# A change to a kernel

A Trainium2 kernel in raw Bass. Each change is traced through the code before it is run; then its result is given, and at the end why.

## The inputs

From the reference program:

~~~python
D_MODEL = 1024
BATCH = 1
SEQ = 512
DEPTH = 2
N_MIXERS = 2
N_A = (DEPTH + 1) // 2
N_B = DEPTH // 2
HG_EXPAND = 128
HG_HEADS = D_MODEL // 128
HG_FDIM = HG_HEADS * HG_EXPAND
HG_VDIM = D_MODEL // HG_HEADS
HG_CHUNK = 64
FOX_HEAD_DIM = 64
FOX_HEADS = D_MODEL // FOX_HEAD_DIM
FOX_BLOCK = 128
D_FF = 4 * D_MODEL
N_MOD = 6
EPS = 1e-6
kernel_name = "hybrid_hgrn2_fox_adaln_block"
_drawn_inputs = setup_inputs
def setup_inputs(seed: int = 0) -> dict:
    key = jax.random.key(seed)
    ks = jax.random.split(key, 20)
    D, F = D_MODEL, HG_FDIM
    nrm = jax.random.normal
    return {
        "x": nrm(ks[0], (BATCH, SEQ, D), jnp.float32),
        "c": nrm(ks[1], (BATCH, D), jnp.float32),
        "w_mod": nrm(ks[2], (DEPTH, D, N_MOD * D), jnp.float32) * (0.5 * D ** -0.5),
        "b_mod": nrm(ks[3], (DEPTH, N_MOD * D), jnp.float32) * 0.02,
        "norm1_w": 1.0 + 0.05 * nrm(ks[4], (DEPTH, D), jnp.float32),
        "norm2_w": 1.0 + 0.05 * nrm(ks[5], (DEPTH, D), jnp.float32),
        "hg_w_in": nrm(ks[6], (N_A, D, 2 * F + 2 * D), jnp.float32) * D ** -0.5,
        "hg_w_out": nrm(ks[7], (N_A, D, D), jnp.float32) * D ** -0.5,
        "hg_lb": 0.5 * nrm(ks[8], (DEPTH + 1, F), jnp.float32),
        "hg_gn_w": 1.0 + 0.05 * nrm(ks[9], (N_A, HG_VDIM), jnp.float32),
        "fox_w_in": nrm(ks[10], (N_B, D, 4 * D + FOX_HEADS), jnp.float32) * D ** -0.5,
        "fox_b_f": jax.random.uniform(ks[11], (N_B, FOX_HEADS), jnp.float32, 1.0, 4.0),
        "fox_qn_w": 1.0 + 0.05 * nrm(ks[12], (N_B, FOX_HEAD_DIM), jnp.float32),
        "fox_kn_w": 1.0 + 0.05 * nrm(ks[13], (N_B, FOX_HEAD_DIM), jnp.float32),
        "fox_w_out": nrm(ks[14], (N_B, D, D), jnp.float32) * D ** -0.5,
        "mlp_w1": nrm(ks[15], (DEPTH, D, D_FF), jnp.float32) * D ** -0.5,
        "mlp_w2": nrm(ks[16], (DEPTH, D_FF, D), jnp.float32) * D_FF ** -0.5,
        "final_w": 1.0 + 0.05 * nrm(ks[17], (D,), jnp.float32),
    }
def setup_inputs(seed=0):
    import zlib
    import numpy as np
    out = dict(_drawn_inputs(seed))
    spreads = {}
    factors = {'norm1_w': 3.949,
     'hg_lb': 8.0,
     'hg_gn_w': 4.854,
     'fox_qn_w': 21.494,
     'fox_kn_w': 8.0,
     'norm2_w': 4.5}
    for name, (base, spread) in spreads.items():
        noise = np.random.default_rng([zlib.crc32(name.encode()), seed]).standard_normal(out[name].shape)
        drawn = base * np.exp(spread * noise) if base else spread * noise
        out[name] = __import__('jax').numpy.asarray(drawn.astype(out[name].dtype))
    for name, factor in factors.items():
        out[name] = (out[name] * factor).astype(out[name].dtype)
    return out
~~~

## The kernel

This version passes the check below. Parts that the changes do not touch are left out, as marked.

~~~python
import numpy as np
import concourse.bass as bass
import concourse.mybir as mybir
from concourse.alu_op_type import AluOpType as ALU
from contextlib import ExitStack
F32 = mybir.dt.float32
F32R = mybir.dt.float32r
BF16 = mybir.dt.bfloat16
U8 = mybir.dt.uint8
ACT = mybir.ActivationFunctionType
AX = mybir.AxisListType
P = 128
T = 512
TT = T // P
D = 1024
KT = D // P
# ... lines 17 to 22 left out
GW = D // GROUPS
# ... lines 24 to 28 left out
C_N1, C_N2, C_FIN, C_LB, C_GN, C_QN, C_KN, C_BF, C_BMOD = 0, 16, 32, 40, 64, 65, 66, 67, 68
C_C = C_BMOD + 96
C_ALL = C_C + 8
SH1, SC1, G1, SH2, SC2, G2 = (8 * i for i in range(6))
MASKED = 8
# ... lines 34 to 39 stand in the diff
    with keep:
        def sem(name):
            return keep.enter_context(nc.semaphore(name))
        def sb(name, shape, dt, ctx=keep):
            return ctx.enter_context(nc.sbuf_tensor(name, shape, dt))
# ... lines 45 to 48 left out
        par = sb("par", [P, C_ALL], F32)
# ... lines 50 to 55 left out
        ident = sb("ident", [P, P], F32)
# ... lines 57 to 60 left out
        rst = sb("rst", [P, 64], F32)
        den = sb("den", [P, 64], F32)
        meand = sb("meand", [P, 2], F32)
        scr = [sb(f"scr{i}", [P, T], F32) for i in range(2)]
# ... lines 65 to 115 left out
        banks = keep.enter_context(nc.psum_tensor("bank03", [P, 4 * T], F32))
        c_bank = banks[:, 0:2 * T]
        ps = [banks[:, T * i:T * i + T] for i in range(4)]
        ps += [keep.enter_context(nc.psum_tensor(f"bank{i}", [P, T], F32)) for i in range(4, 8)]
# ... lines 120 to 137 left out
        x_sq, x_upd = sem("x_sq"), sem("x_upd")
        x_acc = sem("x_acc")
        pe_half = sem("pe_half")
        n_sum, n_var, n_rst, n_bc = (sem(n) for n in ("n_sum", "n_var", "n_rst", "n_bc"))
# ... lines 142 to 155 left out
        fss = sem("fss")
        f_gate = sem("f_gate")
        f_var, f_rst, f_nrm, f_tr, f_te, f_lo = (
            sem(n) for n in ("f_var", "f_rst", "f_nrm", "f_tr", "f_te", "f_lo"))
        s_pe, s_ns, s_p, s_n, s_tr, s_pt, s_pv, s_o = (
# ... lines 161 to 166 stand in the diff
        UPD_AT = [0, 12, 20, 30, 42, 50]
        SQ_AT = {1: 0, 2: 12, 3: 22, 4: 34}
        ADD_AT = {1: 0, 2: 9, 3: 16, 4: 25}
        SUMS_BANK = {1: (0, 6), 2: (2, 3), 3: (0, 6), 4: (2, 3)}
        SPREAD_BANK = {1: (4, 5), 2: (2, 3), 3: (4, 5), 4: (2, 3)}
        def from_w_out(n):
            return n in (1, 3)
        def part(th):
            return slice(TH * th, TH * th + TH)
        def norm_at(n, th):
            return 2 * n + th
        def h_at(n, th, k):
            return KT + 2 * KT * (n - 1) + KT * th + k + 1
        def squares_at(n, th):
            return SQ_AT[n] + ((8, 12) if from_w_out(n) else (8, 10))[th]
        def adds_at(n, th):
            return ADD_AT[n] + ((6, 9) if from_w_out(n) else (6, 7))[th]
        def t_buf(th, k):
            i = (KT * th + k) % 4
            return scr[i // 2][:, part(i % 2)]
# ... lines 187 to 217 left out
        V, S, G, PE = nc.vector, nc.scalar, nc.gpsimd, nc.tensor
# ... lines 219 to 222 left out
        def cols(t, i):
            return t[:, P * i:P * (i + 1)]
# ... lines 225 to 238 left out
        def _(sp):
            sp.dma_start(par[:, :], params).then_inc(par_in, 16)
            for i in range(4):
                sp.dma_start(x[:, 2 * i:2 * i + 2, :], x_t[:, 2 * i:2 * i + 2, :]).then_inc(x_in[i], 16)
            def first_rows(m):
                sp.dma_start(modf[:, m, :], mod_rows[m]).then_inc(modf_in[m], 16)
            def weight(quad, j):
                sp.dma_start(raw[:, j, :], stream[bass.ds(quad * 4 + j, 1)].rearrange("b p n -> (b p) n")
                             ).then_inc(raw_in[j], 16)
            def modulation(m, s):
                sp.wait_ge(mod_used, m - 1)
                sp.dma_start(mring[:, s, :], mod_rows[bass.ds(m + 16, 1)].rearrange("b p n -> (b p) n")
# ... lines 251 to 258 left out
            for j in range(4):
                sp.wait_ge(w_lo, j + 1)
                weight(1, j)
                if j < 2:
                    sp.dma_start(mring[:, j, :], mod_rows[16 + j]).then_inc(mod_in[j], 16)
                else:
                    modulation(j, j % 2)
            def both(first, end, ahead):
                with sp.Fori(first, end) as q:
                    for j in range(4):
                        sp.wait_ge(w_lo, (q - 1) * 4 + j + 1)
                        weight(q, j)
                        modulation((q - ahead) * 4 + j, j % 2)
            def alone(first, end):
                with sp.Fori(first, end) as q:
                    for j in range(4):
                        sp.wait_ge(w_lo, (q - 1) * 4 + j + 1)
                        weight(q, j)
            both(2, 9, 1)
            alone(9, 11)
# ... lines 279 to 288 stand in the diff
            def hi_ahead(quad, j):
                act.wait_ge(pe_blk, quad * 4 + j + 1)
                act.wait_ge(raw_in[j], quad * 16 + 32)
                S.activation(whi[:, j, :], raw[:, j, :], ACT.Copy).then_inc(w_hi, 1)
            def upper(n, th, first, end, h, shift):
                for k in range(first, end):
                    act.wait_ge(h_t, h_at(n, th, k))
                    S.activation(h[0][:, k, part(th)], t_buf(th, k), ACT.Identity,
                                 bias=mod[:, shift + k:shift + k + 1]).then_inc(h_hi, 1)
            def upper_32(n, first, end, h, shift):
                for k in range(first, end):
                    at = KT + POOL_LOWS * (n // 2) + k + 1
                    act.wait_ge(h_t, h_at(n, 0, k))
                    S.activation(t_buf(0, k), t_buf(0, k), ACT.Identity,
                                 bias=mod[:, shift + k:shift + k + 1]).then_inc(h_32, 1)
                    act.wait_ge(h_32, at)
                    S.activation(h[0][:, k, part(0)], t_buf(0, k), ACT.Copy).then_inc(h_hi, 1)
            def square(n, upd, i, add, t, cols_, dst):
                act.wait_ge(x_upd, upd)
                act.wait_ge(x_acc, add)
                S.activation(dst[:, cols_], x[:, t, cols_], ACT.Square).then_inc(x_sq, 1)
            def square_half(n, th, t):
# ... lines 311 to 313 left out
                square(n, upd, 0, add, t, part(th), sqb)
            act.wait_ge(par_in, 16)
            S.activation(csil[:, :], par[:, C_C:C_C + KT], ACT.Silu).then_inc(cact, 1)
            act.wait_ge(lb_mx, 1)
            S.activation(lbc[:, 24:48], lbc[:, 0:24], ACT.Exp).then_inc(lb_ex, 1)
            for i in range(4):
# ... lines 320 to 322 left out
                S.activation(scr[i % 2][:, :], x[:, 2 * i, :], ACT.Square).then_inc(sq0, 1)
                if i in (1, 2):
                    act.wait_ge(c_bc, 1)
                    S.activation(cb[:, T * (i - 1):T * i], ps[i - 1][:, :], ACT.Copy).then_inc(cb_in, 1)
            def first_hi(j):
                act.wait_ge(raw_in[j], 16)
                S.activation(whi[:, j, :], raw[:, j, :], ACT.Copy).then_inc(w_hi, 1)
            def upper_0(k):
# ... lines 331 to 336 left out
                S.activation(scr[k % 2][:, :], xn[:, k, :], ACT.Identity, scale=gain[:, k:k + 1],
                             bias=mod[:, SH1 + k:SH1 + k + 1]).then_inc(h_32, 1)
                act.wait_ge(h_32, k + 1)
                S.activation(h0[0][:, k, :], scr[k % 2][:, :], ACT.Copy).then_inc(h_hi, 1)
# ... lines 341 to 345 left out
            for k in range(1, KT):
                if k >= SCALES:
                    m = KT + k
                    act.wait_ge(scale_mul, k - SCALES + 1)
                    S.activation(modf[:, m, :], modf[:, m, :], ACT.Copy,
                                 accum_out=mod[:, m:m + 1]).then_inc(scale_sum, 1)
                upper_0(k)
            def odd_columns(g, j):
                act.wait_ge(qup, 18 * g + j + 1)
                S.activation(qx[:, j, :, P:QX],
                             second_halves(hq[:, j, :], 1).rearrange("p (t b) o -> p t (b o)", t=TT), ACT.Copy
                             ).then_inc(q_odd, 1)
            def hg_dense(s, b):
# ... lines 359 to 366 left out
                if b < 2:
                    S.activation(hgate[:, j, :], ps[6 + j][:, :], ACT.Silu).then_inc(ev_g, 1)
                elif b < 4:
                    if g:
                        act.wait_ge(lvl, 18 * s + 2)
                    S.activation(qx[:, j, :, 0:P], ps[4 + j][:, :].rearrange("p (t q) -> p t q", q=P), ACT.Silu).then_inc(ev_q, 1)
                elif b < 6:
                    S.activation(hf[:, at, :], ps[6 + j][:, :], ACT.Sigmoid)
                    S.activation(hk[:, at, :], ps[6 + j][:, :], ACT.Sigmoid, scale=-1.0).then_inc(ev_f, 1)
                elif b == 7:
                    for i in range(2):
                        S.activation(hv[:, 2 * i:2 * i + 2, GW * (g % 2):GW * (g % 2) + GW],
                                     ps[(4 if g else 2) + i][:, :].rearrange("p (t v) -> p t v", v=GW), ACT.Copy).then_inc(ev_v, 1)
# ... lines 380 to 385 left out
            def hg_core(s, slot):
                p0 = 2 * (s % 2)
                if slot == SPLITS - 1:
                    for j in range(GH):
                        act.wait_ge(lvl, 18 * s + 16 + 2)
                        S.activation(hf[:, p0 + j, :], level_bank(j)[:, :], ACT.Copy)
                        S.activation(hk[:, p0 + j, 256:512], ps[1][:, 256 * j:256 * j + 256], ACT.Copy).then_inc(off, 1)
                elif slot == SPLITS:
                    for j in range(GH):
                        act.wait_ge(o_pe, 2 * s + j + 1)
                        S.activation(hk[:, p0 + j, :], ps[3 - j][:, :], ACT.Square)
                        S.activation(hq[:, j, :], ps[3 - j][:, :], ACT.Copy).then_inc(o_ev, 1)
                elif slot == SPLITS + 2:
                    for j in range(GH):
                        act.wait_ge(y_t, 2 * s + j + 1)
                        S.activation(y0[0][:, 2 * s + j, :], scr[j][:, :], ACT.Copy).then_inc(y_hi, 1)
# ... lines 402 to 408 left out
            def turnover(n, q0, h, shift):
# ... lines 410 to 424 left out
                if from_w_out(n):
# ... lines 426 to 433 left out
                    upper_32(n, 4, POOL_LOWS, h, shift)
                    square_half(n, 1, 7)
                    upper(n, 0, POOL_LOWS, KT, h, shift)
                    hi_ahead(q0, 3)
                    upper(n, 1, 0, KT, h, shift)
# ... lines 439 to 446 stand in the diff
                    hi_ahead(q0, 1)
                    upper(n, 0, 0, 3, h, shift)
                    hi_ahead(q0, 2)
                    upper(n, 0, 3, 6, h, shift)
                    square_half(n, 1, 7)
# ... lines 452 to 454 left out
            def mlp(layer, a, h, shift):
                base = layer * LAYER_QUADS + Q_MLP
                for half in range(2):
                    with act.Fori(0, 4) as q:
                        for j in range(4):
# ... lines 460 to 463 left out
                            S.activation(scr[j % 2][:, :], ps[j][:, :], ACT.Relu).then_inc(ff_r, 1)
                            hi_ahead(q + base + 8 * half, j)
                            act.wait_ge(ff_sq, ff_n + 1)
                            S.activation(tile(a[0], q * 4 + j), scr[j % 2][:, :], ACT.Copy).then_inc(ff_hi, 1)
                    if layer == 0 and half:
                        act.wait_ge(wf_in, 16)
                        S.activation(wfs[0][:, :], wf[:, :], ACT.Copy).then_inc(f_w, 1)
# ... lines 471 to 481 left out
            def fox_evict(s, b):
                n = 4 * L + 6 + 8 * s + b
                g = s + 1
                what, j, bank = dense_of(s, b)
                act.wait_ge(pe_blk, n + 1)
                if what == "g":
                    S.activation(gs[:, j, :], ps[bank + j][:, :], ACT.Copy).then_inc(fx_g, 1)
                elif what in "qk" and j:
                    w = "qk".index(what)
                    for i in range(2):
# ... lines 492 to 496 left out
                        S.activation((sqb, acc)[i][:, :], ps[bank + i][:, :], ACT.Square)
                        S.activation(qkt[w][:, 2 * i:2 * i + 2, :],
                                     ps[bank + i][:, :].rearrange("p (t v) -> p t v", v=GW),
                                     ACT.Copy).then_inc(fx_q, 1)
                elif what == "v" and j:
                    for i in range(2):
                        S.activation(vt[:, 2 * i:2 * i + 2, GW * (g % 2):GW * (g % 2) + GW],
                                     ps[bank + i][:, :].rearrange("p (t v) -> p t v", v=GW), ACT.Copy).then_inc(fx_v, 1)
# ... lines 505 to 507 left out
            def exponents(s, u):
# ... lines 509 to 512 left out
                S.activation(prob[:, u % 2, 0:n], scr[u % 2][:, 0:n], ACT.Exp, scale=-1.0,
                             bias=small[:, c:c + 1], accum_out=den[:, c:c + 1]).then_inc(s_p, 1)
            def gates(s):
                act.wait_ge(fx_g, 2 * s + 2)
                S.activation(gs[:, :, :], gs[:, :, :], ACT.Sigmoid).then_inc(f_gate, 1)
            def turned_out(s, f, w):
                act.wait_ge(f_tr, turns_done(s, f, w))
                S.activation(qk_hi[w][:, f, :], ps[turn_bank(s, f, w)][:, :], ACT.Copy,
                             scale=(qkw[:, 0:1], par[:, C_KN:C_KN + 1])[w]).then_inc(f_te, 1)
            def y_upper(s):
                for f in range(2):
                    act.wait_ge(fy_t, 2 * s + f + 1)
                    S.activation(y1[0][:, 2 * s + f, :], (acc, sqb)[f][:, :], ACT.Copy).then_inc(fy_hi, 1)
# ... lines 526 to 529 left out
            S.activation(gs[:, 0, :], ps[0][:, :], ACT.Abs, bias=par[:, C_BF:C_BF + 1]).then_inc(ac, 1)
            act.wait_ge(ac, 1)
            S.activation(gs[:, 0, :], gs[:, 0, :], ACT.Exp, scale=-1.0).then_inc(ac, 1)
            act.wait_ge(ac, 2)
            S.activation(gs[:, 0, :], gs[:, 0, :], ACT.Ln, bias=1.0).then_inc(f_ln, 1)
# ... lines 535 to 570 left out
        def _(pool):
            G.memset(ident[:, :], 0.0).then_inc(gp, 1)
            G.memset(mhalf[:, :], -0.5).then_inc(gp, 1)
# ... lines 574 to 579 left out
            G.tensor_copy(identb[:, :], ident[:, :]).then_inc(gp, 1)
            G.memset(causal[:, :], 0.0).then_inc(gp, 1)
# ... lines 582 to 585 left out
            G.memset(dots[:, 0:1], 0.0).then_inc(consts, 1)
            at_gp = [6]
            def mask(lv):
# ... lines 589 to 594 left out
                G.memset(v[:, :, 1, :], 1.0).then_inc(gp, 1)
# ... lines 596 to 599 left out
                G.affine_select(out=v[:, :, 1, :], in_=v[:, :, 1, :], compare_op=ALU.is_gt, fill=0.0,
                                base=m, pattern=[[2 * m, nb], [0, m]], channel_multiplier=-1).then_inc(gp, 1)
                pool.wait_ge(gp, n + 3)
                G.tensor_copy(masks[:, lv, :], mtmp[:, :]).then_inc(gp, 1)
# ... lines 604 to 606 left out
            def lo(quad_plus, j):
                pool.wait_ge(w_hi, quad_plus * 4 + j + 1)
                G.tensor_tensor(wlo[:, j, :], raw[:, j, :], whi[:, j, :].bitcast(F32), ALU.subtract).then_inc(w_lo, 1)
            def root(ready, ready_at, n, done, at=0):
                pool.wait_ge(ready, ready_at)
                G.tensor_tensor(rst[:, at:at + n], ssq[:, at:at + n], mhalf[:, 0:n], ALU.pow).then_inc(done, 1)
            pool.wait_ge(n_var, 1)
            for i in (0, 2):
                ins = G.tensor_tensor(rst[:, i:i + 2], ssq[:, i:i + 2], mhalf[:, 0:2], ALU.pow)
# ... lines 616 to 620 left out
            for k in range(SCALES, KT):
                pool.wait_ge(modf_in[KT + k], 16)
                G.tensor_tensor(modf[:, KT + k, :], modf[:, KT + k, :], cb[:, :], ALU.mult).then_inc(scale_mul, 1)
# ... lines 624 to 626 left out
            G.memset(mtmp[:, 0:1], 0.0).then_inc(masked, 1)
            for s in range(GROUPS):
                p0 = 2 * (s % 2)
                for slot in range(len(ENDS[s])):
                    if slot < SPLITS - 1:
                        lv, m = slot + 1, 1 << slot
                        shape = [P, T // (2 * m), m]
                        for j in range(GH):
# ... lines 635 to 638 left out
                            G.tensor_tensor(kv[:, :, 0, :], kv[:, :, 0, :], tv[:, :, 1, 0:1].broadcast_to(shape),
                                            ALU.mult).then_inc(kup if last else kread, 1)
                            if not last:
                                pool.wait_ge(kread, 14 * s + 2 * slot + j + 1)
                                pool.wait_ge(qup, 18 * s + 2 * lv + j + 1)
                                G.tensor_tensor(tv[:, :, 0, 0], tv[:, :, 0, 0], tv[:, :, 1, 0],
                                                ALU.mult).then_inc(kup, 1)
                    if slot == SPLITS + 1:
                        root(g_var, s + 1, 4 * GH, g_rst)
            def half_root(n, th):
                root(n_var, norm_at(n, th), 2, n_rst, 2 * th)
            def lower_tokens(n, h):
                for k in range(POOL_LOWS):
                    pool.wait_ge(h_hi, h_at(n, 0, k))
                    G.tensor_tensor(h[1][:, k, part(0)], t_buf(0, k), h[0][:, k, part(0)].bitcast(F32),
# ... lines 654 to 660 left out
                for w in range(2):
                    for i in range(2):
                        root(f_var, 4 * s + 2 * w + i + 1, 8, f_rst, 16 * w + 8 * i)
            half_root(3, 0)
            lower_tokens(3, h3)
# ... lines 666 to 671 stand in the diff
                pe.wait_ge(w_hi, quad * 4 + j + 1)
                pe.wait_ge(w_lo, quad * 4 + j + 1)
            def product(out, w, k, hh, first, last):
                wh, wl = whi[:, w, P * k:P * k + P], wlo[:, w, P * k:P * k + P]
                PE.matmul(out, wh, hh[0], start=first, stop=False)
                PE.matmul(out, wh, hh[1], start=False, stop=False)
                return PE.matmul(out, wl, hh[0], start=False, stop=last)
            def feature_block(quad, j, bank, h, k0=0, first=True, last=True):
                split(quad, j)
                for k in range(KT):
                    mm = product(ps[bank][:, :], j, k, [h[0][:, k0 + k, :], h[1][:, k0 + k, :]],
                                 first and k == 0, last and k == KT - 1)
                mm.then_inc(pe_blk, 1)
            def half_block(quad, j, out, h, th, k0=0, first=True, last=True, between=None):
                if th == 0:
                    split(quad, j)
                for k in range(KT):
                    mm = product(out[:, part(th)], j, k, [h[0][:, k0 + k, part(th)], h[1][:, k0 + k, part(th)]],
                                 first and k == 0, last and k == KT - 1)
                    if between is not None and k in between:
                        between[k]()
                return mm
            def spread_c():
                pe.wait_ge(cact, 1)
                for k in range(KT):
                    mm = PE.transpose(cols(ps[k // 4], k % 4), csil[:, k:k + 1].broadcast_to([P, P]), ident[:, :])
                mm.then_inc(c_bc, 1)
            def norm_0():
                sums = NORM0_BANKS[0]
                for i in range(4):
                    pe.wait_ge(add0, i + 1)
                    for t in range(TT):
                        mm = PE.matmul(sums[:, t:t + 1], cols((sqb, acc)[i % 2], t), meand[:, 0:1],
                                       start=i == 0 and t == 0, stop=i == 3, skip_group_check=True)
                    mm.then_inc(sq0_used if i < 3 else n_sum, 1)
            def spread_0():
                pe.wait_ge(n_rst, 1)
                for t in range(TT):
# ... lines 710 to 721 stand in the diff
                mm.then_inc(n_sum, 1)
            def spread(n, th):
                bank = ps[SPREAD_BANK[n][th]]
                pe.wait_ge(n_rst, norm_at(n, th))
                if from_w_out(n) and th == 0:
                    pe.wait_ge(x_upd, UPD_AT[3 * (n > 2)] + 9)
                for i in range(2):
                    mm = PE.transpose(cols(bank, i), rst[:, 2 * th + i:2 * th + i + 1].broadcast_to([P, P]), ident[:, :])
                mm.then_inc(n_bc, 1)
# ... lines 731 to 734 left out
            def half_feature(n, half, bank, h, between=None):
                if half == 0:
                    split(n // 4, n % 4)
                for k in range(4 * half, 4 * half + 4):
                    mm = product(ps[bank][:, :], n % 4, k, [h[0][:, k, :], h[1][:, k, :]], k == 0, k == KT - 1)
                    if between is not None and k == 4 * half + 1:
                        between()
                if half:
                    mm.then_inc(pe_blk, 1)
            def quarter_token(n, quarter, bank, h, between=None):
# ... lines 745 to 747 left out
                for k in (2 * quarter, 2 * quarter + 1):
                    w0 = slice(GW * (k % 4), GW * (k % 4) + GW)
                    for t in range(TT):
                        o = ps[bank + t // 2][:, GW * (t % 2):GW * (t % 2) + GW]
                        hh, hl = cols(h[0][:, k, :], t), cols(h[1][:, k, :], t)
                        PE.matmul(o, hh, whi[:, j, w0], start=k == 0 and t % 2 == 0, stop=False, skip_group_check=True)
                        PE.matmul(o, hl, whi[:, j, w0], start=False, stop=False, skip_group_check=True)
                        mm = PE.matmul(o, hh, wlo[:, j, w0], start=False, stop=k == KT - 1, skip_group_check=True)
                    if between is not None and k == 2 * quarter:
                        between()
# ... lines 758 to 860 left out
            def w_out(quad, y, y_done, upd0, n):
# ... lines 862 to 868 left out
                for j in range(4):
                    pe.wait_ge(x_upd, upd0 + j + 1)
                    between = {0: {5: lambda: sums(n, 0)}, 1: {2: lambda: spread(n, 0)}}.get(j)
                    half_block(quad + 1, j, ps[4 + j], y, 1, between=between).then_inc(pe_blk, 1)
# ... lines 873 to 885 left out
            def mlp(layer, h, a, n):
                base = layer * LAYER_QUADS + Q_MLP
                for half in range(2):
                    first = 0
                    if half == 0:
                        for th in range(2):
                            for pair in range(2):
                                for k in range(KT):
                                    if pair == 0:
                                        pe.wait_ge(h_lo, h_at(n, th, k))
                                    for j in (2 * pair, 2 * pair + 1):
                                        if th == 0 and k == 0:
                                            split(base, j)
                                        mm = product(ps[j][:, part(th)], j, k, [h[0][:, k, part(th)], h[1][:, k, part(th)]],
# ... lines 900 to 902 left out
                                    if th == 0 and k == (5, 3)[pair]:
                                        (sums, spread)[pair](n, 1)
# ... lines 905 to 914 left out
                                pe.wait_ge(ff_lo, 32 * layer + 16 * half + KT * (j + 1))
                            feature_block(q + base + 8 * half + 4, j, 4 + j // 2, a, k0=KT * (j % 2),
                                          first=j % 2 == 0, last=j % 2 == 1)
                quad, n = base + 15, 2 * layer + 2
                for th in range(2):
# ... lines 920 to 925 stand in the diff
                            mm.then_inc(pe_blk, 1)
                        elif j % 2:
                            mm.then_inc(pe_half, 1)
            w_out(Q_OUT, y0, (y_lo, KT), 0, 1)
            mlp(0, h1, a0, 1)
            L = LAYER_QUADS
            def fox_half(s, i, between=None):
                b, half = i // 2, i % 2
                n, g = 4 * L + 6 + 8 * s + b, s + 1
                what, j, bank = dense_of(s, b)
# ... lines 936 to 950 left out
                if what == "g":
                    half_feature(n, half, bank + j, h2, between)
                else:
                    quarter_token(n, 2 * j + half, bank, h2, between)
            def turn(s, f, w):
                bank = ps[turn_bank(s, f, w)]
# ... lines 957 to 969 left out
                for t in range(TT):
                    mm = PE.transpose(cols(bank, t), cols(qkt[w][:, t, :], f), ident[:, :])
                mm.then_inc(f_tr, 1)
            def scores(s, pair):
# ... lines 974 to 980 left out
                for m, (q, k) in enumerate(((qk_hi[0], qk_hi[1]), (qk_hi[0], qk_lo[1]), (qk_lo[0], qk_hi[1]))):
                    for b in range(2):
                        head = slice(DH * b, DH * b + DH)
                        PE.matmul(ps[3 * b][:, 0:n], q[head, f, P * i:P * i + P], k[head, f, 0:n],
                                  start=m == 0, stop=False, skip_group_check=True)
                for b in range(2):
                    PE.matmul(ps[3 * b][:, n - P:n], identb[:, :], causal[:, :],
# ... lines 988 to 998 left out
            def values(s, pair):
# ... lines 1000 to 1007 left out
                for t in range(i + 1):
                    for b in range(2):
                        v0 = GW * (s % 2) + DH * (2 * f + b)
                        mm = PE.matmul(ps[2][DH * b:DH * b + DH, P * i:P * i + P], vt[:, t, v0:v0 + DH],
                                       cols(pT[:, b, :], t), start=t == 0, stop=t == i, skip_group_check=True)
                mm.then_inc(s_pv, 1)
            def token_half(n, bank, th, k):
# ... lines 1015 to 1018 left out
                for t in (2 * th, 2 * th + 1):
                    o = ps[bank + th][:, GW * (t % 2):GW * (t % 2) + GW]
                    hh, hl = cols(h2[0][:, k, :], t), cols(h2[1][:, k, :], t)
                    PE.matmul(o, hh, whi[:, j, w0], start=k == 0 and t % 2 == 0, stop=False, skip_group_check=True)
                    PE.matmul(o, hl, whi[:, j, w0], start=False, stop=False, skip_group_check=True)
                    mm = PE.matmul(o, hh, wlo[:, j, w0], start=False, stop=k == KT - 1, skip_group_check=True)
# ... lines 1025 to 1027 left out
            for th in range(2):
                for k in range(KT):
                    pe.wait_ge(h_lo, h_at(2, th, k))
                    token_half(4 * L, 4, th, k)
                    wh, wl = cols(wfs[0], k), cols(wfs[1], k)
                    PE.matmul(ps[0][:, part(th)], wh, h2[0][:, k, part(th)], start=k == 0, stop=False)
                    PE.matmul(ps[0][:, part(th)], wh, h2[1][:, k, part(th)], start=False, stop=False)
                    mm = PE.matmul(ps[0][:, part(th)], wl, h2[0][:, k, part(th)], start=False, stop=k == KT - 1)
                    if th == 0 and k == 3:
                        sums(2, 1)
# ... lines 1038 to 1050 left out
            for s in range(GROUPS):
                for u in range(UNITS):
# ... lines 1053 to 1056 left out
                    between = None
                    if turn_of(s, u):
                        def between():
                            turn(*turn_of(s, u))
                    if s == u == 0:
                        fox_half(0, 0, between)
                    transposes(s, u)
                    for i in FHALVES[s][u] if s or u else ():
                        fox_half(s, i, between)
# ... lines 1066 to 1069 left out
                            pe.wait_ge(fx_g, 2 * GROUPS)
                        w_out_begin(L + Q_OUT, y1, done, done + FPIECES[u])
                        done += FPIECES[u]
                    if u % 2:
                        values(s, u // 2)
# ... lines 1075 to 1082 stand in the diff
            def link(ins):
                chain[0] += 1
                ins.then_inc(dv, 1)
                dve.wait_ge(dv, chain[0])
            def eps_var(bank_cols, n, at=0):
                return V.tensor_scalar(ssq[:, at:at + n], bank_cols, EPS, None, ALU.add)
            def normed_0(k):
                return V.tensor_tensor(xn[:, k, :], x[:, k, :], NORM0_BANKS[1][:, :], ALU.mult)
            def lower_0(k):
                dve.wait_ge(h_hi, k + 1)
                V.tensor_tensor(h0[1][:, k, :], scr[k % 2][:, :], h0[0][:, k, :].bitcast(F32),
                                ALU.subtract).then_inc(h_lo, 1)
            def variance(n, th):
                dve.wait_ge(n_sum, norm_at(n, th))
                eps_var(ps[SUMS_BANK[n][th]][:, 0:2], 2, 2 * th).then_inc(n_var, 1)
            def scaled_tokens(n, th, first, end):
                if first == 0:
                    dve.wait_ge(n_bc, norm_at(n, th))
                for k in range(first, end):
                    if KT * th + k >= 4:
                        dve.wait_ge(h_lo, h_at(n, th, k) - 4)
                    V.scalar_tensor_tensor(out=t_buf(th, k), in0=x[:, k, part(th)],
                                           scalar=gain[:, KT * n + k:KT * n + k + 1],
                                           in1=ps[SPREAD_BANK[n][th]][:, 0:TH], op0=ALU.mult, op1=ALU.mult).then_inc(h_t, 1)
# ... lines 1107 to 1109 left out
            def lower_tokens(n, th, first, end, h, shift):
                for k in range(first, end):
                    dve.wait_ge(h_hi, h_at(n, th, k))
                    V.scalar_tensor_tensor(out=h[1][:, k, part(th)], in0=t_buf(th, k),
                                           scalar=mod[:, shift + k:shift + k + 1],
                                           in1=h[0][:, k, part(th)].bitcast(F32), op0=ALU.add,
                                           op1=ALU.subtract).then_inc(h_lo, 1)
            def modulation(mq, j):
# ... lines 1118 to 1121 left out
                V.tensor_tensor_reduce(out=mring[:, s, :], in0=mring[:, s, :], in1=cb[:, :], scale=1.0, scalar=0.0,
                                       op0=ALU.mult, op1=ALU.add, accum_out=dots[:, j:j + 1]).then_inc(mod_used, 1)
# ... lines 1124 to 1131 left out
            def add_bias(lo_, hi_):
                link(V.tensor_tensor(mod[:, lo_:hi_], mod[:, lo_:hi_], par[:, C_BMOD + lo_:C_BMOD + hi_], ALU.add))
            def gains(i, norm_col, scale_col):
                link(V.scalar_tensor_tensor(out=gain[:, KT * i:KT * i + KT], in0=mod[:, scale_col:scale_col + KT],
                                            scalar=1.0, in1=par[:, norm_col:norm_col + KT],
                                            op0=ALU.add, op1=ALU.mult))
# ... lines 1138 to 1141 left out
            lb = [par[:, C_LB + KT * i:C_LB + KT * i + KT] for i in range(3)]
# ... lines 1143 to 1147 left out
            V.tensor_scalar(qkw[:, :], par[:, C_QN:C_QN + 1], DH ** -0.5, None, ALU.mult)
# ... lines 1149 to 1155 left out
            for i in range(4):
# ... lines 1157 to 1162 left out
                V.tensor_tensor(b, b, scr[i % 2][:, :], ALU.add).then_inc(add0, 1)
# ... lines 1164 to 1178 left out
            dve.wait_ge(n_bc, 1)
# ... lines 1180 to 1197 left out
            def hg_dense(s, b):
                n, g, j = 6 + 8 * s + b, s + 1, b % 2
                if b in (4, 5):
# ... lines 1201 to 1205 left out
                    V.tensor_scalar(hk[:, at, :], hk[:, at, :], lbc[:, 8 + c:9 + c], None, ALU.mult).then_inc(kf, 1)
                    dve.wait_ge(ev_q, 2 * g + j + 1)
                    dve.wait_ge(kf, 2 * g + j + 1)
                    V.tensor_tensor(hq[:, j, :].rearrange("p (t q) -> p t q", q=P), qx[:, j, :, 0:P],
                                    hf[:, at, :].rearrange("p (t q) -> p t q", q=P), ALU.mult).then_inc(qup, 1)
# ... lines 1211 to 1218 left out
            def hg_core(s, slot):
                p0 = 2 * (s % 2)
                lv, m = slot + 1, 1 << slot
                for j in range(GH):
                    q, f = hq[:, j, :], hf[:, p0 + j, :]
                    if slot < SPLITS - 1:
# ... lines 1225 to 1232 left out
                        V.tensor_tensor(qv[:, :, 1, :], qv[:, :, 1, :],
                                        tv[:, :, 0, 0:1].broadcast_to([P, T // (2 * m), m]), ALU.mult).then_inc(qup, 1)
# ... lines 1235 to 1246 left out
                    elif slot == SPLITS:
                        dve.wait_ge(o_ev, 2 * s + j + 1)
                        dve.wait_ge(ev_g, 2 * s + j + 1)
                        V.tensor_tensor(hgate[:, j, :], hgate[:, j, :], q, ALU.mult).then_inc(hgo, 1)
# ... lines 1251 to 1253 left out
                elif slot == SPLITS + 2:
                    for j in range(GH):
# ... lines 1256 to 1259 left out
                        V.scalar_tensor_tensor(out=scr[j][:, :], in0=hgate[:, j, :], scalar=par[:, C_GN:C_GN + 1],
                                               in1=ps[1 + 2 * j][:, :], op0=ALU.mult, op1=ALU.mult).then_inc(y_t, 1)
# ... lines 1262 to 1284 left out
            def update(t, bank, cols_, gate):
                V.scalar_tensor_tensor(out=x[:, t, cols_], in0=ps[bank][:, cols_], scalar=mod[:, gate + t:gate + t + 1],
                                       in1=x[:, t, cols_], op0=ALU.mult, op1=ALU.add).then_inc(x_upd, 1)
            def added(square_at, cols_):
                dve.wait_ge(x_sq, square_at)
                V.tensor_tensor(acc[:, cols_], acc[:, cols_], sqb[:, cols_], ALU.add).then_inc(x_acc, 1)
            def turnover(n, q0, gate, half0, h, shift):
# ... lines 1292 to 1301 left out
                for t in range(full_, KT):
                    dve.wait_ge(pe_half, half0 + t - full_ + 1)
                    update(t, t - full_, part(0), gate)
                    if t < KT - 1:
                        added(SQ_AT[n] + t + 1, part(0))
                def second_update(t):
                    dve.wait_ge(pe_blk, 4 * q0 + per * (t + 1))
                    update(t, (4 if from_w_out(n) else 6) + t - full_, part(1), gate)
                def second_added(t):
                    if t < KT - 1:
                        added(SQ_AT[n] + KT + t - full_ + 1, part(1))
# ... lines 1313 to 1352 left out
                    second(7)
                    normed_tokens(n, 0, 6, KT, h, shift)
                    low_of(7)
                variance(n, 1)
                for k in range(0, KT, 2):
# ... lines 1358 to 1364 stand in the diff
            def first_part(q0, gate, start_at):
                with dve.Fori(0, 4) as q:
                    for j in range(0, 4, 2):
                        n = q * 2 + j // 2
                        dve.wait_ge(pe_blk, (q + q0) * 4 + j + 2)
                        V.scalar_tensor_tensor(out=tile(x, n), in0=ps[4 + j // 2][:, :], scalar=col(mod, n + gate),
                                               in1=tile(x, n), op0=ALU.mult, op1=ALU.add).then_inc(x_upd, 1)
# ... lines 1372 to 1383 left out
            def mlp(layer, a, gate, half0, h, shift):
                base = layer * LAYER_QUADS + Q_MLP
                for half in range(2):
                    with dve.Fori(0, 4) as q:
                        for j in range(4):
                            n = q * 4 + (32 * layer + 16 * half + j)
                            dve.wait_ge(ff_r, n + 1)
                            V.tensor_tensor(scr[j % 2][:, :], scr[j % 2][:, :], scr[j % 2][:, :], ALU.mult).then_inc(ff_sq, 1)
# ... lines 1392 to 1395 left out
                            V.tensor_tensor(tile(a[1], q * 4 + j), scr[j % 2][:, :], tile(a[0], q * 4 + j).bitcast(F32),
# ... lines 1397 to 1408 left out
            def sums(g, w):
                for i in range(2):
                    dve.wait_ge(fx_q, 4 * g + 2 * w + i + 1)
                    V.tensor_reduce(out=ssq[:, 16 * w + 8 * i:16 * w + 8 * i + 8],
                                    in_=(sqb, acc)[i][:, :].rearrange("p (a d) -> p a d", d=DH), axis=AX.X,
                                    op=ALU.add).then_inc(fss, 1)
                    dve.wait_ge(fss, 4 * g + 2 * w + i + 1)
                    at = slice(16 * w + 8 * i, 16 * w + 8 * i + 8)
                    V.tensor_scalar(ssq[:, at], ssq[:, at], 1.0 / DH, EPS, ALU.mult, ALU.add).then_inc(f_var, 1)
            def normed(g, w):
                for i in range(2):
                    dve.wait_ge(f_rst, 4 * g + 2 * w + i + 1)
                    v = qkt[w][:, 2 * i:2 * i + 2, :].rearrange("p t (a d) -> p (t a) d", d=DH)
                    V.tensor_tensor(v, v, rst[:, 16 * w + 8 * i:16 * w + 8 * i + 8].unsqueeze(2).broadcast_to([P, 8, DH]),
                                    ALU.mult).then_inc(f_nrm, 1)
# ... lines 1424 to 1450 left out
            def scaled(c):
# ... lines 1452 to 1456 left out
                V.tensor_scalar(prob[:, u % 2, 0:n], prob[:, u % 2, 0:n], over, None, ALU.mult).then_inc(s_n, 1)
# ... lines 1458 to 1460 left out
            def gated(s):
                dve.wait_ge(f_gate, s + 1)
                for f in range(2):
                    if f:
                        dve.wait_ge(s_pv, UNITS // 2 * s + 2 * TT)
                    V.tensor_tensor((acc, sqb)[f][:, :], (ot, ps[2])[f][:, :], gs[:, f, :], ALU.mult).then_inc(fy_t, 1)
# ... lines 1467 to 1477 left out
            V.tensor_tensor_scan(out=gs[:, 1, :], data0=prob[:, 0, :], data1=scr[1][:, :], initial=0.0,
                                 op0=ALU.mult, op1=ALU.add).then_inc(f_out, 1)
# ... lines 1480 to 1527 left out
def _laid_out(i):
    def feature_block(w, n):
        return w[:, P * n:P * n + P].reshape(KT, P, P).transpose(1, 0, 2).reshape(P, D)
    def token_blocks(w, c0):
        part = w[:, c0:c0 + GW].reshape(2, 4, P, GW).transpose(0, 2, 1, 3)
# ... lines 1533 to 1587 left out
    args.append(nc.dram_tensor("out_t", (P, KT, T), F32, kind="ExternalOutput").ap())
# ... lines 1589 to 1592 left out
~~~

## The check

Each version is built for the chip and then run in the instruction-level simulator with its race detector on. The run must end, and the outputs must be finite and agree with the reference within bounds. A version can fail by a data race, a semaphore race, a deadlock, NaN or inf, wrong values, a read of memory that it has not written, or a refusal by the build. The simulator fills memory that was never written with NaN and refuses most reads of bytes that still belong to an earlier tile.

## Change 1, to the kernel above

~~~diff
--- before.py
+++ after.py
@@ -34,6 +34,7 @@
 SPLITS = 9
 SCALES = 3
 POOL_LOWS = 6
+POOL_LAST = 2
 QX = P + P // 2
 def build(nc, x_t, stream, mod_rows, w_forget, params, out_t):
     keep = ExitStack()
@@ -161,6 +162,7 @@
             sem(n) for n in ("s_pe", "s_ns", "s_p", "s_n", "s_tr", "s_pt", "s_pv", "s_o"))
         fy_t, fy_hi, fy_lo = (sem(n) for n in ("fy_t", "fy_hi", "fy_lo"))
         out_t_ready, out_done = sem("out_t_ready"), sem("out_done")
+        bc_again, last_bc, out_first = sem("bc_again"), sem("last_bc"), sem("out_first")
         TH = T // 2
         NORM0_BANKS = ps[2:4]
         OUT_UPD, MLP_UPD, LAST_UPD = 12, 8, 10
@@ -279,10 +281,18 @@
             both(11, 23, 3)
             sp.dma_start(wf[:, :], w_forget).then_inc(wf_in, 16)
             alone(23, QUADS)
-            for th in range(2):
-                for k in range(0, KT, 2):
-                    sp.wait_ge(out_t_ready, KT * th + k + 2)
-                    sp.dma_start(out_t[:, k:k + 2, part(th)], x[:, k:k + 2, part(th)]).then_inc(out_done, 16)
+            def store(k, th):
+                sp.dma_start(out_t[:, k:k + 2, part(th)], x[:, k:k + 2, part(th)]).then_inc(out_done, 16)
+            for k in range(0, KT, 2):
+                sp.wait_ge(out_t_ready, k + 2)
+                store(k, 0)
+            for k in range(POOL_LAST, KT - 2, 2):
+                sp.wait_ge(out_t_ready, KT + k + 2 - POOL_LAST)
+                store(k, 1)
+            sp.wait_ge(out_first, POOL_LAST)
+            store(0, 1)
+            sp.wait_ge(out_t_ready, 2 * KT - POOL_LAST)
+            store(KT - 2, 1)
             sp.wait_ge(out_done, 16 * KT)
         @block.scalar
         def _(act):
@@ -439,8 +449,13 @@
                     return
                 else:
                     if n == 4:
+                        for k in range(POOL_LAST):
+                            S.activation(x[:, k, part(1)], x[:, k, part(1)], ACT.Copy,
+                                         scale=par[:, C_FIN + k:C_FIN + k + 1])
                         square_half(n, 1, 6)
                         square_half(n, 1, 7)
+                        act.wait_ge(bc_again, 1)
+                        S.activation(scr[0][:, part(1)], ps[0][:, 0:TH], ACT.Copy).then_inc(last_bc, 1)
                         return
                     hi_ahead(q0, 0)
                     square_half(n, 1, 6)
@@ -666,6 +681,9 @@
             half_root(3, 1)
             half_root(4, 0)
             half_root(4, 1)
+            pool.wait_ge(last_bc, 1)
+            for k in range(POOL_LAST):
+                G.tensor_tensor(x[:, k, part(1)], x[:, k, part(1)], scr[0][:, part(1)], ALU.mult).then_inc(out_first, 1)
         @block.tensor
         def _(pe):
             def split(quad, j):
@@ -710,12 +728,17 @@
                     mm = PE.transpose(cols(NORM0_BANKS[1], t), rst[:, t:t + 1].broadcast_to([P, P]), ident[:, :])
                 mm.then_inc(n_bc, 1)
             def sums(n, th):
+                first_sums(n, th)
+                last_sums(n, th)
+            def first_sums(n, th):
                 bank = ps[SUMS_BANK[n][th]]
                 pe.wait_ge(x_acc, adds_at(n, th))
-                pe.wait_ge(x_sq, squares_at(n, th))
                 for i in range(2):
                     PE.matmul(bank[:, i:i + 1], cols(acc, 2 * th + i), meand[:, 0:1], start=i == 0, stop=False,
                               skip_group_check=True)
+            def last_sums(n, th):
+                bank = ps[SUMS_BANK[n][th]]
+                pe.wait_ge(x_sq, squares_at(n, th))
                 for i in range(2):
                     mm = PE.matmul(bank[:, i:i + 1], cols(sqb, 2 * th + i), meand[:, 0:1], start=False, stop=True,
                                    skip_group_check=True)
@@ -920,6 +943,8 @@
                     for j in range(4):
                         out = ps[(0, 6)[th] + j // 2]
                         between = {0: {5: lambda: sums(n, 0)}, 1: {5: lambda: spread(n, 0)}}.get(j) if th else None
+                        if th and j == 3 and n == 4:
+                            between = {3: lambda: first_sums(4, 1)}
                         mm = half_block(quad, j, out, a, th, k0=KT * (j % 2), first=j % 2 == 0, last=j % 2 == 1,
                                         between=between)
                         if th:
@@ -1075,8 +1100,11 @@
             w_out_begin(L + Q_OUT, y1, done, 4 * EARLY)
             w_out(L + Q_OUT, y1, (fy_lo, KT), UPD_AT[3], 3)
             mlp(1, h3, a1, 3)
-            sums(4, 1)
+            last_sums(4, 1)
             spread(4, 1)
+            for i in range(2):
+                mm = PE.transpose(cols(ps[0], i), rst[:, 2 + i:3 + i].broadcast_to([P, P]), ident[:, :])
+            mm.then_inc(bc_again, 1)
         @block.vector
         def _(dve):
             chain = [0]
@@ -1358,7 +1386,7 @@
                     normed_tokens(n, 1, k, k + 2, h, shift)
             def finished(th):
                 dve.wait_ge(n_bc, norm_at(4, th))
-                for k in range(KT):
+                for k in range(POOL_LAST * th, KT):
                     V.scalar_tensor_tensor(out=x[:, k, part(th)], in0=x[:, k, part(th)],
                                            scalar=par[:, C_FIN + k:C_FIN + k + 1],
                                            in1=ps[SPREAD_BANK[4][th]][:, 0:TH], op0=ALU.mult, op1=ALU.mult).then_inc(out_t_ready, 1)
~~~

### Trace

1. The diff, hunk by hunk.
- `POOL_LAST = 2` is new.
- Semaphores `bc_again, last_bc, out_first` are new.
- SP: the final stores go through `store(k, th)`, with new waits on `out_t_ready` and `out_first`.
- ACT, n == 4: two in-place scalings of `x[:, k, part(1)]` by `C_FIN`, and after the last squares a copy of `ps[0][:, 0:TH]` into `scr[0][:, part(1)]`.
- Pool: two multiplies of `x[:, 0..1, part(1)]` by `scr[0]`.
- PE: `sums` is split into `first_sums` and `last_sums`; the x_sq wait moves behind the acc matmuls for every norm.
- PE, last MLP quad: `first_sums(4, 1)` runs inside th = 1, j = 3, after k = 3.
- PE tail: `last_sums(4, 1)`, `spread(4, 1)`, then two transposes into ps[0].
- DVE: `finished(1)` starts at k = 2.

2. Do the store counts agree? `finished(0)` increments `out_t_ready` 8 times and `finished(1)` 6 times, 14 in all. First half: waits 2, 4, 6, 8. Second half: `range(2, 6, 2)` gives k = 2, with wait 8+2+2-2 = 10 (tiles 2 and 3 are increments 9 and 10), and k = 4 with wait 12. Then `out_first` 2 for tiles 0 and 1, and `2 * KT - POOL_LAST` = 14 for tiles 6 and 7. Stores: 4+2+1+1 = 8, each adding 16, so `out_done` reaches 128 = 16 * KT. Every tile is stored once, after its own writer.

3. Does ACT scale tiles 0 and 1 too early? Their final update by DVE is announced by `x_upd`. `square` waits for that before each ACT Square. `squares_at(4, 0)` is 34+8: six full squares and two half ones; the second-half squares 43 and 44 follow the scalings. So by count the full squares of tiles 0 and 1 come before them on ACT. The ACT loop for the full tiles is left out, but that count fixes how many there are. The read by Square precedes the write: `square` also waits `x_acc` for the later tiles, and DVE's adds behind that count had waited `x_sq` for the squares of tiles 0 and 1. Sums later read acc and sqb, never x, so scaling cannot change the variance.

4. Does anyone else touch those bytes meanwhile? `finished(0)` writes `part(0)`, and `store(0, 0)` reads `part(0)`. The remaining second-half updates are of tiles 6 and 7. Disjoint bytes. Operands: SBUF float32 in place with a [P, 1] scale, a form the code has in `turned_out` (Copy with a pointer scale) and in `upper_32` (in place).

5. Does Pool see the scaled x? The scalings carry no increment. Pool waits `last_bc`, incremented by a later ACT activation on completion; strict FIFO places the scalings before it. `scr[0]` is written by that same activation. Pool touches SBUF only, which its lack of PSUM access demands. The two Pool multiplies touch different tiles and read nothing from one another, so the lack of a barrier between Q7 cores does not matter. `out_first` reaches 2 only when both are complete.

6. Is `scr[0][:, part(1)]` free? Its earlier readers are DVE squares, ACT's copies and DVE's lower parts in the last feed-forward quad, announced by `ff_lo`. PE waits for `ff_lo` before the second-layer blocks, and `bc_again` comes after them on PE. ACT waits `bc_again` before the copy. Closed through PE.

7. Is ps[0] free for the repeat transposes? In the last quad, th = 0 puts tile 6 in ps[0] and tile 7 in ps[1]. DVE reads ps[0] in `update(6, 0, part(0), gate)`. PE has since waited `x_acc` 32, whose add of tile 6's second half lies behind that update on DVE. ACT reads ps[0] only after `bc_again`, while DVE reads ps[3] in `finished(1)`: different banks. The transposes write columns 0 to 255, and ACT reads 0:256, all written. `rst[:, 2:4]` is ready because `spread(4, 1)` waited `n_rst` 9 just before on PE.

8. Early `first_sums(4, 1)`: bank ps[3], columns 0 and 1. The open group at that point is in ps[7] (th = 1, j = 3). `start` clears has_written bits in bank 3 only. The previous use of ps[3] was the feed-forward block j = 3, whose Relu read lies behind `ff_lo`. `last_sums` continues with start=False, and nothing writes bank 3 between them: sums(4, 0) and spread(4, 0) are in ps[2]. The accumulation holds.

9. Can the wait inside j = 3 deadlock? It wants `adds_at(4, 1)` = 25+7 = 32: five full adds, tile 6 first half, tile 6 second half. The last needs `second_update(6)`, waiting `pe_blk` at 4*q0+14. If q0 is base+12, that is two blocks into quad base+15, met by j = 0 and j = 1 at th = 1. Between the first-half squares and ACT's second-half square of tile 6 stand only the two unwaited scalings. DVE's `variance(4, 0)` and `finished(0)` need sums at j = 0 and spread at j = 1, both already issued. A cycle would arise only if DVE ran `second_update(7)`, needing j = 3, before `second_added(6)`. That order for n = 4 lies in lines 1313 to 1352, left out. Nothing printed shows it reversed; `second(7)` appears as one unit in another branch.

10. Is acc final when read early? `second_added` skips t = 7, so add 32 is the last write to acc's second half, and the wait equals it. ACT's square of tile 7 writes sqb only.

11. The moved x_sq wait for other norms: did it guard a bank? n = 1 and 3, th = 0: bank 0 holds tile 4's first half, and the six adds include tile 4, so its update is past. th = 1: bank 6 holds tile 6's second half; nine adds include tile 6. n = 2: banks 2 and 3, idle since `ff_lo`. The sqb matmuls still wait x_sq in `last_sums`. Closed by the add counts.

12. Tail cycle: ACT's square of tile 7 → `last_sums` → variance → Pool root → spread → `bc_again` → ACT copy → Pool multiply → SP. Pool issues `half_root(4, 1)` before `last_bc`, ACT issues the square before `bc_again`. No loop. The value is x · fin · rst, the same product.

13. Weighing: counts, banks and bytes all close. The riskiest new access is Pool's read-modify-write of `x[:, 0..1, part(1)]`, closed by `pool.wait_ge(last_bc, 1)` behind ACT's FIFO. The residual doubt is DVE's unseen order around tile 7, which would give a hang. The forecast is that the version passes.

Verdict before the run: it passes the check (chance of passing: 84 in 100).

### Result

The version passed the check.

## Why change 1 passed

A near version failed with a data race:

~~~text
PsumBankConflict: PSUM bank conflict (core 0): Activation READ(bank03) and the earlier DVE READ(bank03) both use PSUM bank 3, partitions 0-31, and nothing orders them: the earlier instruction is DVE instruction #1436 and engine Activation is only synchronized with DVE instructions through #1430.
[cut]
~~~

From that version to this one:

~~~diff
--- before.py
+++ after.py
@@ -163,5 +163,5 @@
         fy_t, fy_hi, fy_lo = (sem(n) for n in ("fy_t", "fy_hi", "fy_lo"))
         out_t_ready, out_done = sem("out_t_ready"), sem("out_done")
-        last_bc, out_first = sem("last_bc"), sem("out_first")
+        bc_again, last_bc, out_first = sem("bc_again"), sem("last_bc"), sem("out_first")
         TH = T // 2
         NORM0_BANKS = ps[2:4]
@@ -455,6 +455,6 @@
                         square_half(n, 1, 6)
                         square_half(n, 1, 7)
-                        act.wait_ge(n_bc, norm_at(4, 1))
-                        S.activation(scr[0][:, part(1)], ps[SPREAD_BANK[4][1]][:, 0:TH], ACT.Copy).then_inc(last_bc, 1)
+                        act.wait_ge(bc_again, 1)
+                        S.activation(scr[0][:, part(1)], ps[0][:, 0:TH], ACT.Copy).then_inc(last_bc, 1)
                         return
                     hi_ahead(q0, 0)
@@ -1103,4 +1103,7 @@
             last_sums(4, 1)
             spread(4, 1)
+            for i in range(2):
+                mm = PE.transpose(cols(ps[0], i), rst[:, 2 + i:3 + i].broadcast_to([P, P]), ident[:, :])
+            mm.then_inc(bc_again, 1)
         @block.vector
         def _(dve):
~~~

The easiest place to break was the second reader of the broadcast. `finished(1)` on DVE reads `ps[SPREAD_BANK[4][1]]`, which is `ps[3]`, once `n_bc` reaches `norm_at(4, 1)` = 9. ACT also needs that broadcast, as an SBUF copy for Pool, which cannot read PSUM.

In the near version ACT waited for the same `n_bc` value and read the same `ps[3]`. One increment released both engines, and nothing ordered them afterwards. The message names the pair: an Activation read and DVE #1436, both in PSUM bank 3, with ACT synchronized only through #1430. The rule is in the message and on the PSUM skill page: two engines in one bank and quadrant conflict, reads against reads included.

Here PE repeats the transposes into `ps[0]`, and ACT reads that bank after `act.wait_ge(bc_again, 1)`. Bank 0 is free by then: its last DVE read, tile 6's first-half update, precedes the add that brings `x_acc` to 32, and PE waited for that in `first_sums(4, 1)`. `finished(1)` stays in bank 3, so the two readers never share a bank.

Pool's multiplies are held by `pool.wait_ge(last_bc, 1)`, on an ACT instruction queued after the scalings. The chip was not run.

The trace in hindsight. The forecast was right. Step 7 decided it: ACT in `ps[0]`, DVE in `ps[3]`, with `x_acc` 32 freeing bank 0. The closing step ranked Pool's multiply as riskier; the near run shows the broadcast's bank was a real danger. Recounted: 14 increments of `out_t_ready`, 8 stores giving 128, 44 squares and 32 adds. Step 9 rested on left-out lines, with q0 taken as base+12 and the order around `second_update(7)` unseen; the pass settles the hang for the simulator. Step 5 leans on ACT's strict FIFO, which this result tests only in the simulator.

To carry over. When a second engine is given a PSUM operand that another engine already reads, check what orders the two reads: waiting on the same producer semaphore does not. A separate bank needs its own proof that its last reader is done.
